# A change to a kernel

A Trainium2 kernel in raw Bass. Each change is traced through the code before it is run; then its result is given, and at the end why.

## The inputs

From the reference program:

~~~python
D_MODEL = 1024
BATCH = 1
SEQ = 512
DEPTH = 2
N_A = DEPTH // 2
N_B = DEPTH - N_A
EPS = 1e-6
D_FF = ((8 * D_MODEL + 3 * 256 - 1) // (3 * 256)) * 256
SSM_EXPAND = 2
D_INNER = SSM_EXPAND * D_MODEL
SSM_HEADDIM = 64
SSM_HEADS = D_INNER // SSM_HEADDIM
SSM_STATE = 128
SSM_GROUPS = 4
SSM_HPG = SSM_HEADS // SSM_GROUPS
CONV_W = 4
SSD_CHUNK = 256
D_XBC = D_INNER + 2 * SSM_GROUPS * SSM_STATE
D_SSM_IN = D_INNER + D_XBC + SSM_HEADS
NSA_HEADS = 16
NSA_KV_HEADS = 4
NSA_GROUP = NSA_HEADS // NSA_KV_HEADS
NSA_HEAD_DIM = 64
CMP_BLOCK = 32
CMP_STRIDE = 16
CMP_HIDDEN = 256
SEL_BLOCK = 64
N_SEL = 16
WINDOW = 512
Q_BLOCK = 128
N_BRANCH = 3
D_NSA_Q = NSA_HEADS * NSA_HEAD_DIM + NSA_HEADS * N_BRANCH
D_KV = 6 * NSA_KV_HEADS * NSA_HEAD_DIM
ROPE_THETA = 500000.0
ROT_DIMS = NSA_HEAD_DIM // 4
DEPTH_2 = 1
CHUNK = 64
GDN_HEADS = 4
GDN_HEAD_DIM = 128
GDN_WIDTH = GDN_HEADS * GDN_HEAD_DIM
GDN_CONV = 4
SB_HEADS = 8
SB_HEAD_DIM = 64
SB_WIDTH = SB_HEADS * SB_HEAD_DIM
def setup_inputs(seed=0):
    out = dict(first_inputs(seed))
    for name, value in second_inputs(seed + 1).items():
        if name != "x":
            out[name + "_2"] = value
    return out
def setup_inputs(seed=0):
    import zlib
    import numpy as np
    out = dict(_drawn_inputs(seed))
    spreads = {}
    factors = {'cmp_pos_k': 6.69,
     'norm_mix_pre_2': 4.022,
     'gdn_norm_w_2': 59.022,
     'norm_mix_post_2': 19.195,
     'norm_ffn_pre_2': 54.252,
     'norm_ffn_post_2': 103.796}
    for name, (base, spread) in spreads.items():
        noise = np.random.default_rng([zlib.crc32(name.encode()), seed]).standard_normal(out[name].shape)
        drawn = base * np.exp(spread * noise) if base else spread * noise
        out[name] = __import__('jax').numpy.asarray(drawn.astype(out[name].dtype))
    for name, factor in factors.items():
        out[name] = (out[name] * factor).astype(out[name].dtype)
    return out
~~~

## The kernel

This version passes the check below. Parts that the changes do not touch are left out, as marked.

~~~python
from contextlib import ExitStack, contextmanager
import numpy as np
import concourse.bass as bass
from concourse import mybir
ALU = mybir.AluOpType
ACT = mybir.ActivationFunctionType
AX = mybir.AxisListType
F32 = mybir.dt.float32
F32R = mybir.dt.float32r
P = 128
T = 512
D = 1024
KC = D // P
TT = T // P
EPS = 1e-6
D_FF, D_INNER, SSM_HEADS, SSM_GROUPS = 2816, 2048, 32, 4
# ... lines 17 to 22 left out
def swiglu_units(layer):
    w_in, w_out, groups = f"ffn_w_in.{layer}", f"ffn_w_out.{layer}", [(0, 8), (8, 8), (16, 6)]
    hidden = [[(w_in, 0, KC, c0 + (g0 + t) * P, P) for t in range(n) for c0 in (0, D_FF)] for g0, n in groups]
    outs = [[(w_out, g0, n, o * P, P) for o in range(KC)] for g0, n in groups]
    return hidden[0] + hidden[1] + outs[0] + hidden[2] + outs[1] + outs[2]
def relu2_units():
    hidden = [[("w_ff1_2.0", 0, KC, (8 * g + t) * P, P) for t in range(8)] for g in range(4)]
    outs = [[("w_ff2_2.0", 8 * g, 8, o * P, P) for o in range(KC)] for g in range(4)]
    return hidden[0] + hidden[1] + outs[0] + hidden[2] + outs[1] + hidden[3] + outs[2] + outs[3]
def unit_list():
    units, at = [], {}
    def part(name, more):
        at[name] = len(units)
# ... lines 36 to 40 left out
    part("ssm_out", [("ssm_w_out.0", 8 * g, 8, o * P, P) for g in range(2) for o in range(KC)])
    part("ffn0", swiglu_units(0))
# ... lines 43 to 61 left out
    return units, at
COLS = {}
def column_list():
# ... lines 65 to 67 left out
    cols += [(n, 8) for n in ("pre_mix0", "post_mix0", "pre_ffn0", "post_ffn0", "pre_mix1", "post_mix1",
# ... lines 69 to 71 left out
    at = 0
    for name, w in cols:
        COLS[name] = (at, w)
        at += w
    return at
# ... lines 77 to 93 left out
def loop(eng, count, links, per):
    with eng.Fori(0, count) as i:
        start = links.n if links else 0
        if links:
            links.more = i * per
        yield i
    if links:
        assert links.n - start == per, (links.n - start, per)
        links.n, links.more = start + count * per, 0
def build(nc, dram):
    units, at = unit_list()
    NU = len(units)
    with ExitStack() as ctx:
# ... lines 107 to 120 left out
        mod = sbuf("mod", 112)
# ... lines 122 to 146 left out
        mod_ready, mod_used, mod_summed, mod_reduced, mod_done = (
            sem("mod_ready"), sem("mod_used"), sem("mod_summed"), sem("mod_reduced"), sem("mod_done"))
# ... lines 149 to 151 left out
        v_link, a_link = sem("v_link"), sem("a_link")
# ... lines 153 to 156 left out
        for n, (name, w) in enumerate([("pre_mix0", 8), *((f"ssm{g}", 4) for g in range(4)), ("post_mix0", 0),
                                       ("pre_ffn0", 8), ("post_ffn0", 0), ("pre_mix1", 8), ("post_mix1", 0),
# ... lines 159 to 163 left out
        splits, k = {}, 0
        for name, w in (("h_mix0", 8), ("ssm", 16), ("h_ffn0", 8), ("ffn0", 22), ("h_kv", 8), ("h_mix1", 8),
# ... lines 166 to 169 left out
        outputs, k = {}, 0
        for name, w in (("ssm", 16), ("ffn0", 24), ("o", 8), ("ffn1", 24), ("out2", 8), ("ffn2", 32)):
            outputs[name] = k
            k += w
        posts = {n: i for i, n in enumerate(("post_mix0", "post_ffn0", "post_mix1", "post_ffn1", "post_mix2",
                                             "post_ffn2"))}
        resid = {"mix0": 0, "ffn0": 8, "mix1": 16, "ffn1": 24, "mix2": 32, "ffn2": 40}
        def sa0(k0):
            return sum(w for name, w in (("ffn0", 22), ("ffn1", 22), ("ffn2", 32)) if splits[name] < k0)
# ... lines 179 to 183 left out
        def load_unit(sp, i, j, wait=True):
# ... lines 185 to 187 left out
        def prep(act, u, i=0):
            s = u % SLOTS
            if u >= NU:
                return
            act.wait_ge(raw_ready[s], i * 16 + 16 * (u // SLOTS + 1))
            if u >= SLOTS:
                act.wait_ge(unit_done, i * SLOTS + u - SLOTS + 1)
            act.activation(w_hi[s][:, :], raw[s][:, :], ACT.Identity).then_inc(hi_done, 1)
# ... lines 196 to 201 left out
        def product(pe, u, hi, lo, i=0, out=None, m=P, blocks=range(KC), src=0, inc=True):
            s = u % SLOTS
            out = G[u % 2] if out is None else out
# ... lines 205 to 228 left out
        def mod_load(act, g, i=0):
            g = i + g
            act.wait_ge(mod_used, g)
            act.dma_start(mod_w[:, :], dram["modw"][bass.ds(g * P, P), :]).then_inc(mod_ready, 16)
# ... lines 233 to 250 left out
        def mod_sum(v, link, g, i=0):
            g = i + g
            src = mod_w[:, :]
            v.wait_ge(mod_ready, g * 16 - 112)
            v.wait_ge(mod_reduced, g)
            link(v.tensor_scalar(mod_acc[:, :], src[:, 0:MODW], csil[:, 0:1], None, ALU.mult))
            for k in range(1, KC):
                ins = v.scalar_tensor_tensor(mod_acc[:, :], src[:, k * MODW:(k + 1) * MODW], csil[:, k:k + 1],
                                             mod_acc[:, :], ALU.mult, ALU.add)
                if k < KC - 1:
                    link(ins)
            ins.then_inc(mod_used, 1)
        def mod_reduce(pe, g, i=0):
            g = i + g
            pe.wait_ge(mod_used, g + 1)
            for b in range(2):
                ins = pe.matmul(modp[:, bass.ds(g * 2 + b, 1)] if not isinstance(g, int) else modp[:, 2 * g + b:2 * g + b + 1],
                                mod_acc[:, b * P:(b + 1) * P], ones1, start=True, stop=True)
            ins.then_inc(mod_reduced, 1)
        def mod_bias(v, g0, n, count):
            v.wait_ge(mod_reduced, count)
            b0 = COLS["mod_b0"][0]
            v.tensor_tensor(mod[:, 2 * g0:2 * (g0 + n)], modp[:, 2 * g0:2 * (g0 + n)],
                            cols[:, b0 + 2 * g0:b0 + 2 * (g0 + n)], ALU.add).then_inc(mod_done, 1)
# ... lines 275 to 346 left out
        def part_low(v, k, dst, i, hi=None):
            hi = u_hi[u_lo.index(dst)] if hi is None else hi
# ... lines 349 to 386 left out
        def residual_vector(v, link, name, gate, nth):
            n, q0 = norms[name]
            gate_times_gain(v, link, name, gate, nth) if gate is not None else link(v.tensor_copy(amul[:, :], col(name, n=8)))
            stat_diag(v, link, n)
            v.wait_ge(rb_done, n + 1)
            for i in range(KC):
                c = slice(i * T, (i + 1) * T)
                link(v.scalar_tensor_tensor(y[:, c], y[:, c], amul[:, i:i + 1], NRM[:, :], ALU.mult, ALU.mult))
                v.tensor_tensor(x[:, c], x[:, c], y[:, c], ALU.add).then_inc(x_done, 1)
        def pre_scalar(act, name, xs, k0, bcol):
            n, q0 = norms[name]
            for i in range(KC):
                act.wait_ge(x_done, xs + i + 1)
                stat_square(act, q0 + i, x[:, i * T:(i + 1) * T])
            stat_root(act, n, q0 + KC, D)
            h_scalar(act, k0, bcol, 0)
        def ffn_steps(groups, per):
            steps, u = [], 0
            order = [("H", 0), ("H", 1), ("O", 0)]
            for g in range(2, len(groups)):
                order += [("H", g), ("O", g - 1)]
            order.append(("O", len(groups) - 1))
            for kind, g in order:
                steps.append((kind, g, groups[g], u))
# ... lines 411 to 417 stand in the diff
                u1, m0 = u0 + du, mod_at(mods, hidden, outs)
                if kind == "H":
                    body = SLOTS // per
                    if outs:
                        pe.wait_ge(yo_done, y0 + outs)
                    def step(j, i=0, started=0):
                        for e in range(started, per):
                            u = u1 + j * per + e
                            if per == 2:
                                pe.wait_ge(sa_done if e == 0 else tn_done,
                                           i * body + (k0 + hidden + j if e else sa0(k0) + hidden + j + 1))
                            else:
                                pe.wait_ge(sa_done, i * body + sa0(k0) + hidden + j)
                            product(pe, u, h_hi, h_lo, i)
                        if mods is not None:
                            mod_reduce(pe, m0 + j, i * body)
                    if g == 0:
                        product_pair(pe, u1, h_hi, h_lo, k0 - KC)
                        if per == 2:
                            step(0, started=2)
                        for j in range(2 // per, body):
                            step(j)
                        with loop(pe, n // body - 1, None, 0) as i:
                            for j in range(body, 2 * body):
                                step(j, i)
                    else:
                        with loop(pe, n // body, None, 0) as i:
                            for j in range(body):
                                step(j, i)
                    hidden += n
                else:
                    pe.wait_ge(hl_done, k0 + sum(groups[:g + 1]))
                    pe.wait_ge(tn_done, k0 + hidden)
                    pe.wait_ge(sa_done, sa0(k0) + hidden + 1)
                    with loop(pe, 2, None, 0) as i:
# ... lines 453 to 460 stand in the diff
            for kind, g, n, du in ffn_steps(groups, per):
                u1, m0 = u0 + du, mod_at(mods, hidden, outs)
                if kind == "H":
                    body = SLOTS // per
                    with loop(act, n // body, None, 0) as i:
                        for j in range(body):
                            if mods is not None:
                                mod_load(act, m0 + j, i * body)
                            for e in range(per):
                                prep(act, u1 + j * per + e + 2, i)
                            k = k0 + hidden + j
                            unit_ready(act, u1 + j * per, i)
                            s = slice((k % 2) * T, (k % 2 + 1) * T)
                            act.activation(sq[:, s], G[(u1 + j * per) % 2][:, :],
                                           ACT.Silu if per == 2 else ACT.Relu).then_inc(sa_done, 1)
                            act.wait_ge(tn_done, i * body + k + 1)
                            act.activation(u_hi[g % 2][:, bass.ds(i * (body * T) + j * T, T)], tn[:, s],
                                           ACT.Identity).then_inc(hh_done, 1)
                    hidden += n
                else:
                    if g == len(groups) - 1:
                        for j in range(KC):
                            prep(act, u1 + j + 2)
                            if j >= 2:
                                post_square(act, name, j - 2, y0 + outs)
                        for j in range(KC - 2, KC):
                            post_square(act, name, j, y0 + outs)
# ... lines 488 to 495 stand in the diff
            hidden = outs = 0
            for kind, g, n, du in ffn_steps(groups, per):
                u1, m0 = u0 + du, mod_at(mods, hidden, outs)
                if kind == "H":
                    body = SLOTS // per
                    with loop(v, n // body, link, 7 * body if mods is not None else 0) as i:
                        for j in range(body):
                            if mods is not None:
                                mod_sum(v, link, m0 + j, i * body)
                            k = k0 + hidden + j
                            s = slice((k % 2) * T, (k % 2 + 1) * T)
                            v.wait_ge(sa_done, i * body + sa0(k0) + hidden + j + 2)
                            v.wait_ge(hl_done, i * body + k - 1)
                            if per == 2:
                                unit_ready(v, u1 + j * per + 1, i)
                                v.tensor_tensor(tn[:, s], sq[:, s], G[(u1 + 1) % 2][:, :], ALU.mult).then_inc(tn_done, 1)
                            else:
                                v.tensor_tensor(tn[:, s], sq[:, s], sq[:, s], ALU.mult).then_inc(tn_done, 1)
                            v.wait_ge(hh_done, i * body + k + 1)
                            d = bass.ds(i * (body * T) + j * T, T)
                            v.tensor_tensor(u_lo[g % 2][:, d], tn[:, s], u_hi[g % 2][:, d].bitcast(F32),
                                            ALU.subtract).then_inc(hl_done, 1)
                    hidden += n
                elif g == len(groups) - 1:
                    for j in range(KC):
                        add_output(v, u1 + j, 0, y[:, j * T:(j + 1) * T], False)
                        if j >= 2:
# ... lines 523 to 532 stand in the diff
        u_hi, u_lo = [], []
        for i in range(2):
            u_hi.append(sbuf(f"u_hi{i}", KC * T, F32R, scope=ffn))
            u_lo.append(sbuf(f"u_lo{i}", KC * T, F32R, scope=ffn))
        y = sbuf("y", KC * T, scope=ffn)
        ffn.close()
        first = ctx.enter_context(ExitStack())
        mod_first = [sbuf(f"mod_first{g}", KC * MODW, scope=first) for g in range(8)]
        first.close()
        mod_first_ready = [sem(f"mod_first_ready{g}") for g in range(8)]
        att = ctx.enter_context(ExitStack())
        h1_hi, h1_lo = u_hi[0], u_lo[0]
        sbuf("att_below", 2 * KC * T, scope=att)
        ksel, kwin = sbuf("ksel", 2 * T, scope=att), sbuf("kwin", 2 * T, scope=att)
        vsel, vwin = sbuf("vsel", 2 * T, scope=att), sbuf("vwin", 2 * T, scope=att)
        rope = sbuf("rope", 2 * T, scope=att)
        kcmp, vcmp = sbuf("kcmp", 2 * NCMP, scope=att), sbuf("vcmp", 256, scope=att, parts=NCMP)
        hid = sbuf("hid", 4 * 124, scope=att)
# ... lines 551 to 574 left out
        uk, ug, uq, uo = at["kv"], at["gates"], at["q"], at["o"]
# ... lines 576 to 646 left out
        def nsa_kv_scalar(act, link):
            act.dma_start(cw1[:, :], dram["cw1"][0:P, :]).then_inc(w1_ready, 16)
            k0 = splits["h_mix1"]
            for t in range(12):
                prep(act, uk + t + 2)
# ... lines 652 to 666 left out
            prep(act, ug + 2)
# ... lines 668 to 719 left out
        def nsa_tensor(pe):
# ... lines 721 to 779 left out
            for o in range(KC):
                if o == 0:
                    pe.wait_ge(ol_done, 8)
                if o >= 2:
                    pe.wait_ge(yo_done, outputs["o"] + o - 1)
                product(pe, uo + o, h_hi, h_lo)
        def nsa_scalar(act, link):
            def query(t):
                prep(act, uq + t + 2)
# ... lines 789 to 819 left out
            for o in range(KC):
                prep(act, uo + o + 2)
                if o >= 2:
                    post_square(act, "post_mix1", o - 2, outputs["o"])
            for o in range(KC - 2, KC):
                post_square(act, "post_mix1", o, outputs["o"])
# ... lines 826 to 916 left out
        uG, uH, uA = at["gdn"], at["gdn_gate"], at["gdn_ab"]
# ... lines 918 to 1036 left out
        def gdn_scalar(act, link):
            for t in range(17):
                prep(act, uG + t + 2)
# ... lines 1040 to 1210 left out
        uS = at["sb"]
# ... lines 1212 to 1267 left out
        def sb_scalar(act, link):
            for t in range(12):
                prep(act, uS + t + 2)
# ... lines 1271 to 1343 left out
        uC = at["sc"]
# ... lines 1345 to 1353 left out
        def sc_scalar(act):
            k0 = splits["sc"]
            for t in range(4):
                for e in range(3):
                    prep(act, uC + 3 * t + e + 2)
# ... lines 1359 to 1383 left out
        uM, uO2 = at["mix"], at["out2"]
        def mix_tensor(pe):
# ... lines 1386 to 1399 left out
            for o in range(KC):
                if o == 0:
                    pe.wait_ge(sg_done, 24)
                if o >= 2:
                    pe.wait_ge(yo_done, outputs["out2"] + o - 1)
                product(pe, uO2 + o, u_hi[0], u_lo[0])
        def mix_scalar(act):
            k0 = splits["mix2"]
            for o in range(KC):
                for b in range(3):
                    n = 3 * o + b
                    prep(act, uM + 5 * o + b + 2)
# ... lines 1412 to 1415 left out
                prep(act, uM + 5 * o + 5)
                prep(act, uM + 5 * o + 6)
                part_high(act, k0 + o, u_hi[0], o)
            for o in range(KC):
                prep(act, uO2 + o + 2)
                if o >= 2:
                    post_square(act, "post_mix2", o - 2, outputs["out2"])
            for o in range(KC - 2, KC):
                post_square(act, "post_mix2", o, outputs["out2"])
# ... lines 1425 to 1465 left out
        ub, ux = at["ssm_bc"], at["ssm_xz"]
        def conv(v, link, src, out, name, i0, taps, bias, fin, dyn=None):
            def w(k):
                a = COLS[name][0] + k
                if dyn is None:
                    return cols[:, a + taps * i0:a + taps * i0 + 1]
                return cols[:, bass.ds(dyn * taps + a, 1)]
            if bias is None:
# ... lines 1474 to 1482 left out
        def ssm_tensor(pe):
            product_pair(pe, 0, h_hi, h_lo, 0, m=(SSM_HEADS, P))
            for t in range(8):
# ... lines 1486 to 1492 left out
                if t in (3, 7):
                    mod_reduce(pe, 8 + t // 4)
# ... lines 1495 to 1510 left out
            def pair(i, j, last=False):
# ... lines 1512 to 1516 left out
                pe.wait_ge(cs_done, t + 9)
                pe.wait_ge(xdt_done, t + 1)
                for s in range(TT):
                    ins = pe.transpose(B4[:, s * P:(s + 1) * P], xss[:, j * T + s * P:j * T + (s + 1) * P], ident)
                ins.then_inc(xt_mm, 1)
                pe.wait_ge(xdt_done, t + 2)
                pe.wait_ge(m_done, t * 2 + 2)
                pe.wait_ge(y_done, t + 1)
                pe.wait_ge(cb_done, 16)
                for s, (o, w) in enumerate(SEG):
                    for hh in range(2):
                        ins = pe.matmul(Y[j][64 * hh:64 * hh + 64, s * P:T],
                                        xdt[j][:, s * P + 64 * hh:s * P + 64 * hh + 64],
                                        seg[:, hh * 1280 + o:hh * 1280 + o + w],
                                        start=(s == 0), stop=(s == 3))
                        if s == TT - 1:
                            ins.then_inc(y_mm, 1)
# ... lines 1534 to 1540 stand in the diff
            with loop(pe, 7, None, 0) as i:
                for j in range(2):
                    pair(i, j)
            pair(7, 0)
            pair(7, 1, last=True)
            def sums(g):
                stat_sums(pe, *norms[f"ssm{g}"], 4)
            def back(g):
                stat_back(pe, norms[f"ssm{g}"][0], (tn_done, splits["ssm"] + 4 * g))
            sums(0)
            back(0)
            sums(1)
            back(1)
            sums(2)
            for o in range(2 * KC):
                g = o // KC
                pe.wait_ge(hl_done, splits["ssm"] + KC * (g + 1))
# ... lines 1558 to 1563 stand in the diff
                    sums(3)
                if o == 2:
                    back(3)
        def ssm_scalar(act, link):
            prep(act, 2)
            act.activation(nega[0:32, 0:1], col("a_log", parts=32), ACT.Exp).then_inc(dt_a, 1)
            act.wait_ge(dt_v, 2)
            act.activation(dts[:, T:2 * T], dts[:, T:2 * T], ACT.Exp, scale=-1.0).then_inc(dt_a, 1)
            act.wait_ge(dt_a, 2)
            act.activation(dts[:, T:2 * T], dts[:, T:2 * T], ACT.Ln, bias=1.0).then_inc(dt_a, 1)
            act.wait_ge(dt_v, 6)
            act.dma_start(dram["acs"], dts[:, 2 * T:3 * T]).then_inc(acs_out, 16)
            for t in range(8):
                prep(act, ub + t + 2)
                if t in (0, 4):
                    mod_load(act, 8 + t // 4)
                act.wait_ge(conv_done, t + 1)
                act.activation(bc[:, t * T:(t + 1) * T], cv[:, (t % 2) * T:(t % 2 + 1) * T], ACT.Silu).then_inc(cs_done, 1)
            act.wait_ge(acs_out, 16)
            act.wait_ge(cb_mm, 16)
            with loop(act, 8, None, 0) as i:
                for j in range(2):
                    t = i * 2 + j
# ... lines 1587 to 1593 stand in the diff
                    act.wait_ge(y_done, t + 1)
                    act.activation(xss[:, j * T:(j + 1) * T], cv[:, j * T:(j + 1) * T], ACT.Silu).then_inc(cs_done, 1)
                    for hh in range(2):
                        act.wait_ge(seg_done, t * 2 + hh + 2)
                        sg = seg[:, hh * 1280:(hh + 1) * 1280]
                        act.activation(sg, sg, ACT.Exp).then_inc(exp_done, 1)
                    unit_ready(act, ux + 2 * j + 1, i)
                    act.activation(zs[:, j * T:(j + 1) * T], G[(ux + 1) % 2][:, :], ACT.Silu).then_inc(zs_done, 1)
            act.wait_ge(y2_done, XS_TILES + 1)
            for g in range(SSM_GROUPS):
                n, q0 = norms[f"ssm{g}"]
                for k in range(4):
                    stat_square(act, q0 + k, ybuf[:, (4 * g + k) * T:(4 * g + k + 1) * T])
                stat_root(act, n, q0 + 4, 512)
                if g >= 2:
                    prep(act, at["ssm_out"] + 2 * g - 2)
                for k in range(4 * g, 4 * g + 4):
# ... lines 1611 to 1618 stand in the diff
                post_square(act, "post_mix0", o, KC)
        def ssm_vector(v, link):
            unit_ready(v, 0)
            v.tensor_scalar(dts[:, 0:T], G[0][0:32, :], col("dt_bias", parts=32), None, ALU.add).then_inc(dt_v, 1)
            v.wait_ge(dt_v, 1)
            v.scalar_tensor_tensor(dts[:, T:2 * T], dts[:, 0:T], -1.0, dts[:, 0:T], ALU.mult, ALU.max).then_inc(dt_v, 1)
            v.wait_ge(dt_a, 1)
            v.tensor_scalar(nega[0:32, 1:2], nega[0:32, 0:1], -1.0, None, ALU.mult).then_inc(dt_v, 1)
            v.wait_ge(dt_a, 3)
            v.scalar_tensor_tensor(dts[:, T:2 * T], dts[:, 0:T], 0.0, dts[:, T:2 * T], ALU.max, ALU.add).then_inc(dt_v, 1)
            v.wait_ge(dt_v, 4)
            v.tensor_scalar(dts[:, 0:T], dts[:, T:2 * T], nega[0:32, 1:2], None, ALU.mult).then_inc(dt_v, 1)
            v.wait_ge(dt_v, 5)
            v.tensor_tensor_scan(dts[:, 2 * T:3 * T], const_row_ones, dts[:, 0:T], 0.0, ALU.mult, ALU.add).then_inc(dt_v, 1)
            for t in range(8):
                u = ub + t
                unit_ready(v, u)
                if t >= 2:
                    v.wait_ge(cs_done, t - 1)
                conv(v, link, G[u % 2][:, :], cv[:, (t % 2) * T:(t % 2 + 1) * T], "conv_w", 16 + t, 4,
                     col("conv_b", 16 + t), conv_done)
                if t in (2, 6):
                    mod_sum(v, link, 8 + t // 4)
            v.wait_ge(dt_t, 2)
            v.tensor_copy(dtok[:, :], B4[:, 0:P]).then_inc(dt_v, 1)
            v.tensor_copy(atok[:, :], B4[:, P:2 * P]).then_inc(dt_v, 1)
            for g in range(SSM_GROUPS):
                for s, (o, w) in enumerate(SEG):
                    v.wait_ge(cb_mm, 4 * g + s + 1)
                    src = (B5, B6, B4, NRM)[s][:, 0:w]
                    a = g * 1280 + o
                    ins = v.tensor_tensor(cbm[:, a:a + P], src[:, 0:P], cst("tri"), ALU.mult)
                    if w > P:
                        ins = v.tensor_copy(cbm[:, a + P:a + w], src[:, P:w])
# ... lines 1653 to 1659 stand in the diff
                    v.wait_ge(cs_done, t + 7)
                    src = G[ux % 2][:, :]
                    conv(v, link, src, cv[:, j * T:(j + 1) * T], "conv_w", 0, 4,
                         cols[:, bass.ds(t + COLS["conv_b"][0], 1)], conv_done, dyn=t)
                    v.wait_ge(acs_in, t * 16 + 16)
                    for hh in range(2):
                        v.wait_ge(y_mm, t * 2 + hh) if (j or hh) else v.wait_ge(y_mm, t * 2 + 1)
                        for s, (o, w) in enumerate(SEG):
                            ins = v.tensor_scalar(seg[:, hh * 1280 + o:hh * 1280 + o + w],
                                                  acsb[:, j * 2 * T + hh * T + s * P:j * 2 * T + (hh + 1) * T],
                                                  atok[:, bass.ds(t * 2 + (s * 32 + hh), 1)], 0.0,
                                                  ALU.subtract, ALU.min)
                        ins.then_inc(seg_done, 1)
                    for hh in range(2):
                        v.wait_ge(exp_done, t * 2 + hh + 1)
                        sg = seg[:, hh * 1280:(hh + 1) * 1280]
                        v.tensor_tensor(sg, sg, cbm[:, bass.ds((i // 2) * 1280, 1280)], ALU.mult).then_inc(m_done, 1)
                    v.wait_ge(xt_mm, t + 1)
                    if j:
                        v.wait_ge(y_mm, t * 2 - 1)
                    else:
                        v.wait_ge(y_mm, t * 2 + 1)
                    v.tensor_tensor(xdt[j][:, :].rearrange("p (s h d) -> p s h d", s=TT, h=2),
# ... lines 1683 to 1689 stand in the diff
                    v.scalar_tensor_tensor(cv[:, j * T:(j + 1) * T], xss[:, j * T:(j + 1) * T],
                                           cols[:, bass.ds(t + COLS["ssm_d"][0], 1)], (B5, B6)[j][:, :],
                                           ALU.mult, ALU.add).then_inc(y_done, 1)
                    v.wait_ge(y_done, t + 2)
                    v.wait_ge(zs_done, t + 2)
                    v.tensor_tensor(ybuf[:, bass.ds(t * T, T)], cv[:, j * T:(j + 1) * T], zs[:, j * T:(j + 1) * T],
                                    ALU.mult).then_inc(y2_done, 1)
            def output(o):
                add_output(v, at["ssm_out"] + o, o, y[:, (o % KC) * T:(o % KC + 1) * T], o < KC)
            for g in range(SSM_GROUPS):
                n, q0 = norms[f"ssm{g}"]
                stat_diag(v, link, n)
                if g == 2:
                    output(0)
                if g == 3:
                    output(2)
                v.wait_ge(rb_done, n + 1)
                for k in range(4 * g, 4 * g + 4):
                    kk = splits["ssm"] + k
                    full_ready(v, kk)
                    v.scalar_tensor_tensor(tn[:, (kk % 2) * T:(kk % 2 + 1) * T], ybuf[:, k * T:(k + 1) * T],
                                           col("ssm_norm", k), NRM[:, :], ALU.mult, ALU.mult).then_inc(tn_done, 1)
                    part_low(v, kk, u_lo[k // 8], k % 8)
                if g == 2:
# ... lines 1714 to 1719 stand in the diff
        block = ctx.enter_context(nc.Block())
        @block.sync
        def _(sp):
            sp.dma_start(cols[:, :], dram["cols"]).then_inc(cols_ready, 16)
            sp.dma_start(x[:, :].rearrange("p (k t) -> p k t", k=KC), dram["x"]).then_inc(x_loaded, 16)
            sp.dma_start(const[:, :], dram["const"]).then_inc(loaded, 16)
            for j in range(SLOTS):
                load_unit(sp, 0, j, wait=False)
            full = NU // SLOTS
            with sp.Fori(1, full) as i:
                for j in range(SLOTS):
                    load_unit(sp, i, j)
            for u in range(full * SLOTS, NU):
                load_unit(sp, u // SLOTS, u % SLOTS)
            sp.wait_ge(x_done, 6 * KC)
            sp.dma_start(dram["out"], x[:, :]).then_inc(out_done, 16)
            sp.wait_ge(out_done, 16)
# ... lines 1737 to 1745 left out
        @block.scalar
        def _(act):
            link = Links(act, a_link)
            for ahead in (zs_done, sa_done):
                act.sem_inc(ahead, 1)
            for g in range(8):
                mod_first_load(act, g)
            act.wait_ge(cols_ready, 16)
            act.activation(csil[:, :], col("c", n=8), ACT.Silu).then_inc(S("c_done"), 1)
            act.wait_ge(x_loaded, 16)
            for q in range(KC):
                stat_square(act, q, x[:, q * T:(q + 1) * T])
            stat_root(act, 0, KC, D)
            prep(act, 0)
            prep(act, 1)
            act.wait_ge(mod_done, 1)
            h_scalar(act, 0, modcol(0), 0)
# ... lines 1763 to 1769 stand in the diff
            nsa_kv_scalar(act, link)
            nsa_scalar(act, link)
            residual_scalar(act, "post_mix1")
            pre_scalar(act, "pre_ffn1", resid["mix1"], splits["h_ffn1"], modcol(88))
            ffn_scalar(act, at["ffn1"], [8, 8, 6], 2, splits["ffn1"], outputs["ffn1"], "post_ffn1")
            residual_scalar(act, "post_ffn1")
            zero = lambda i: col("zero", i)
            pre_scalar(act, "pre_mix2", resid["ffn1"], splits["h_mix2"], zero)
            gdn_scalar(act, link)
            sb_scalar(act, link)
            sc_scalar(act)
            mix_scalar(act)
            residual_scalar(act, "post_mix2")
            pre_scalar(act, "pre_ffn2", resid["mix2"], splits["h_ffn2"], zero)
            ffn_scalar(act, at["ffn2"], [8, 8, 8, 8], 1, splits["ffn2"], outputs["ffn2"], "post_ffn2")
            residual_scalar(act, "post_ffn2")
        @block.vector
        def _(v):
            link = Links(v, v_link)
            for ahead in (xdt_done, y_done, seg_done, y2_done):
                v.sem_inc(ahead, 1)
            v.wait_ge(cols_ready, 16)
            v.wait_ge(S("c_done"), 1)
            for g in range(8):
                mod_first_sum(v, link, g)
                if g == 6:
                    v.wait_ge(loaded, 16)
                    stat_diag(v, link, 0)
            mod_bias(v, 0, 8, 8)
# ... lines 1799 to 1811 stand in the diff
            h_vector(v, norms["pre_mix1"][0], splits["h_kv"], modcol(48))
            nsa_kv_vector(v, link)
            nsa_vector(v, link)
            residual_vector(v, link, "post_mix1", 80, 3)
            one_plus_scale(v, link, "pre_ffn1", 96, 3)
            stat_diag(v, link, norms["pre_ffn1"][0])
            h_vector(v, norms["pre_ffn1"][0], splits["h_ffn1"], modcol(88))
            ffn_vector(v, link, at["ffn1"], [8, 8, 6], 2, splits["ffn1"], outputs["ffn1"], "post_ffn1")
            residual_vector(v, link, "post_ffn1", 104, 3)
            zero = lambda i: col("zero", i)
            link(v.tensor_copy(amul[:, :], col("pre_mix2", n=8)))
            stat_diag(v, link, norms["pre_mix2"][0])
            h_vector(v, norms["pre_mix2"][0], splits["h_mix2"], zero)
            gdn_vector(v, link)
            sb_vector(v, link)
            sc_vector(v, link)
            mix_vector(v, link)
            residual_vector(v, link, "post_mix2", None, 0)
            link(v.tensor_copy(amul[:, :], col("pre_ffn2", n=8)))
            stat_diag(v, link, norms["pre_ffn2"][0])
            h_vector(v, norms["pre_ffn2"][0], splits["h_ffn2"], zero)
            ffn_vector(v, link, at["ffn2"], [8, 8, 8, 8], 1, splits["ffn2"], outputs["ffn2"], "post_ffn2")
            residual_vector(v, link, "post_ffn2", None, 0)
        @block.tensor
        def _(pe):
            pe.sem_inc(y_mm, 1)
            pe.wait_ge(cols_ready, 16)
            for g in range(8):
                if g == 3:
                    stat_sums(pe, 0, 0, KC)
                if g == 7:
                    pe.wait_ge(loaded, 16)
                    stat_back(pe, 0)
                mod_first_reduce(pe, g)
            ssm_tensor(pe)
            residual_tensor(pe, "post_mix0", (tn_done, splits["h_ffn0"]))
# ... lines 1848 to 1854 stand in the diff
            stat_back(pe, n, (x_done, 2 * KC))
            nsa_kv_tensor(pe)
            nsa_tensor(pe)
            residual_tensor(pe, "post_mix1", (ol_done, 8))
            n, q0 = norms["pre_ffn1"]
            stat_sums(pe, n, q0, KC)
            stat_back(pe, n, (x_done, 3 * KC))
            ffn_tensor(pe, at["ffn1"], [8, 8, 6], 2, splits["ffn1"], outputs["ffn1"])
            residual_tensor(pe, "post_ffn1", (tn_done, splits["h_mix2"]))
            n, q0 = norms["pre_mix2"]
            stat_sums(pe, n, q0, KC)
            stat_back(pe, n, (x_done, 4 * KC))
            gdn_tensor(pe)
            sb_tensor(pe)
            sc_tensor(pe)
            mix_tensor(pe)
            residual_tensor(pe, "post_mix2", (br_done, 24))
# ... lines 1872 to 1874 left out
            ffn_tensor(pe, at["ffn2"], [8, 8, 8, 8], 1, splits["ffn2"], outputs["ffn2"])
            residual_tensor(pe, "post_ffn2", (tn_done, splits["ffn2"]))
def kernel(**inputs):
# ... lines 1878 to 1893 left out
    units, at = unit_list()
# ... lines 1895 to 1977 left out
~~~

## The check

Each version is built for the chip and then run in the instruction-level simulator with its race detector on. The run must end, and the outputs must be finite and agree with the reference within bounds. A version can fail by a data race, a semaphore race, a deadlock, NaN or inf, wrong values, a read of memory that it has not written, or a refusal by the build. The simulator fills memory that was never written with NaN and refuses most reads of bytes that still belong to an earlier tile.

## Change 1, to the kernel above

~~~diff
--- before.py
+++ after.py
@@ -411,7 +411,9 @@
                 u += groups[g] * per if kind == "H" else KC
             return steps
         def mod_at(mods, hidden, outs):
-            return None if mods is None else mods + hidden + outs // 2
+            return None if mods is None else mods + hidden + outs
+        def output_mods(mods, g):
+            return 0 if mods is None or g > 1 else (4, 3)[g]
         def ffn_tensor(pe, u0, groups, per, k0, y0, mods=None):
             hidden = outs = 0
             for kind, g, n, du in ffn_steps(groups, per):
@@ -453,8 +455,8 @@
                         for j in range(4):
                             pe.wait_ge(yo_done, i * 4 + y0 + outs + j - 1)
                             product(pe, u1 + j, u_hi[g % 2], u_lo[g % 2], i, blocks=range(n))
-                            if mods is not None and g < 2 and j % 2:
-                                mod_reduce(pe, m0 + j // 2, i * 2)
+                            if j < output_mods(mods, g):
+                                mod_reduce(pe, m0 + j, i * output_mods(mods, g))
                     outs += KC
         def ffn_scalar(act, u0, groups, per, k0, y0, name, mods=None):
             hidden = outs = 0
@@ -488,8 +490,8 @@
                     else:
                         with loop(act, 2, None, 0) as i:
                             for j in range(4):
-                                if mods is not None and g < 2 and j % 2 == 0:
-                                    mod_load(act, m0 + j // 2, i * 2)
+                                if j < output_mods(mods, g):
+                                    mod_load(act, m0 + j, i * output_mods(mods, g))
                                 prep(act, u1 + j + 2, i)
                     outs += KC
         def ffn_vector(v, link, u0, groups, per, k0, y0, name, mods=None):
@@ -523,10 +525,10 @@
                             post_sum(v, name, j - 1)
                     outs += KC
                 else:
-                    with loop(v, 2, link, 14 if mods is not None and g < 2 else 0) as i:
+                    with loop(v, 2, link, 7 * output_mods(mods, g)) as i:
                         for j in range(4):
-                            if mods is not None and g < 2 and j % 2:
-                                mod_sum(v, link, m0 + j // 2, i * 2)
+                            if j < output_mods(mods, g):
+                                mod_sum(v, link, m0 + j, i * output_mods(mods, g))
                             add_output(v, u1 + j, 0, y[:, bass.ds(i * (4 * T) + j * T, T)], g == 0, i)
                     outs += KC
         ffn = ctx.enter_context(ExitStack())
@@ -1534,7 +1536,6 @@
                 if not last:
                     pe.wait_ge(zs_done, t + 2)
                     product(pe, u + 1, h_hi, h_lo, i)
-                mod_reduce(pe, 10 + j, i * 2)
             pe.wait_ge(conv_done, 8)
             product(pe, ux, h_hi, h_lo)
             product(pe, ux + 1, h_hi, h_lo)
@@ -1558,6 +1559,8 @@
                 if o >= 2:
                     pe.wait_ge(yo_done, o - 1)
                 product(pe, at["ssm_out"] + o, u_hi[g], u_lo[g])
+                if 3 <= o < 13:
+                    mod_reduce(pe, 7 + o)
                 if o == 0:
                     back(2)
                 if o == 1:
@@ -1587,7 +1590,6 @@
                     act.wait_ge(seg_done, t * 2 + 1)
                     act.dma_start(acsb[:, j * 2 * T:(j + 1) * 2 * T].rearrange("p (h t) -> p h t", h=2),
                                   dram["acs"][bass.ds(t * 2, 2), :].unsqueeze(0).to_broadcast([P, 2, T])).then_inc(acs_in, 16)
-                    mod_load(act, 10 + j, i * 2)
                     prep(act, ux + 2 * j + 2, i)
                     prep(act, ux + 2 * j + 3, i)
                     act.wait_ge(conv_done, t + 9)
@@ -1611,8 +1613,11 @@
                     part_high(act, splits["ssm"] + k, u_hi[k // 8], k % 8)
                 if g >= 2:
                     prep(act, at["ssm_out"] + 2 * g - 1)
-            for o in range(4, 2 * KC):
-                prep(act, at["ssm_out"] + o + 2)
+            for o in range(3, 2 * KC):
+                if o < 13:
+                    mod_load(act, 7 + o)
+                if o >= 4:
+                    prep(act, at["ssm_out"] + o + 2)
                 if o >= KC + 2:
                     post_square(act, "post_mix0", o - KC - 2, KC)
             for o in range(KC - 2, KC):
@@ -1653,7 +1658,7 @@
                     ins.then_inc(cb_done, 1)
             v.wait_ge(dt_v, 8)
             v.wait_ge(cb_done, 16)
-            with loop(v, 8, link, 2 * (7 + 3)) as i:
+            with loop(v, 8, link, 2 * 3) as i:
                 for j in range(2):
                     t = i * 2 + j
                     unit_ready(v, ux + 2 * j, i)
@@ -1683,7 +1688,6 @@
                                     B4[:, :].rearrange("p (s h d) -> p s h d", s=TT, h=2),
                                     dtok[:, :].rearrange("p (s h) -> p s h", s=TT)[:, :, bass.ds(t * 2, 2)]
                                     .unsqueeze(3).to_broadcast([P, TT, 2, 64]), ALU.mult).then_inc(xdt_done, 1)
-                    mod_sum(v, link, 10 + j, i * 2)
                     v.wait_ge(y_mm, t * 2 + 3)
                     v.wait_ge(cs_done, t + 9)
                     v.wait_ge(y2_done, t + 1)
@@ -1714,6 +1718,8 @@
                     output(1)
             for o in range(3, 2 * KC):
                 output(o)
+                if o < 13:
+                    mod_sum(v, link, 7 + o)
                 if o >= KC + 2:
                     post_sum(v, "post_mix0", o - KC - 1)
         const_row_ones = cst("onesf", parts=32, w=1).to_broadcast([32, T])
@@ -1763,7 +1769,7 @@
             ssm_scalar(act, link)
             residual_scalar(act, "post_mix0")
             pre_scalar(act, "pre_ffn0", resid["mix0"], splits["h_ffn0"], modcol(24))
-            ffn_scalar(act, at["ffn0"], [8, 8, 6], 2, splits["ffn0"], outputs["ffn0"], "post_ffn0", 26)
+            ffn_scalar(act, at["ffn0"], [8, 8, 6], 2, splits["ffn0"], outputs["ffn0"], "post_ffn0", 20)
             nsa_load(act)
             residual_scalar(act, "post_ffn0")
             pre_scalar(act, "pre_mix1", resid["ffn0"], splits["h_kv"], modcol(48))
@@ -1799,13 +1805,13 @@
             one_plus_scale(v, link, "pre_mix0", 8, 1)
             h_vector(v, 0, 0, modcol(0))
             ssm_vector(v, link)
-            mod_bias(v, 8, 16, 26)
+            mod_bias(v, 8, 12, 20)
             residual_vector(v, link, "post_mix0", 16, 2)
             one_plus_scale(v, link, "pre_ffn0", 32, 2)
             stat_diag(v, link, norms["pre_ffn0"][0])
             h_vector(v, norms["pre_ffn0"][0], splits["h_ffn0"], modcol(24))
-            ffn_vector(v, link, at["ffn0"], [8, 8, 6], 2, splits["ffn0"], outputs["ffn0"], "post_ffn0", 26)
-            mod_bias(v, 24, 32, 56)
+            ffn_vector(v, link, at["ffn0"], [8, 8, 6], 2, splits["ffn0"], outputs["ffn0"], "post_ffn0", 20)
+            mod_bias(v, 20, 36, 56)
             residual_vector(v, link, "post_ffn0", 40, 2)
             one_plus_scale(v, link, "kv_norm", 56, 3)
             stat_diag(v, link, norms["pre_mix1"][0])
@@ -1848,7 +1854,7 @@
             n, q0 = norms["pre_ffn0"]
             stat_sums(pe, n, q0, KC)
             stat_back(pe, n, (x_done, KC))
-            ffn_tensor(pe, at["ffn0"], [8, 8, 6], 2, splits["ffn0"], outputs["ffn0"], 26)
+            ffn_tensor(pe, at["ffn0"], [8, 8, 6], 2, splits["ffn0"], outputs["ffn0"], 20)
             residual_tensor(pe, "post_ffn0", (tn_done, splits["h_kv"]))
             n, q0 = norms["pre_mix1"]
             stat_sums(pe, n, q0, KC)
~~~

### Trace

1. Hunks in order.
   - `mod_at` returns `mods + hidden + outs`. New `output_mods` gives 4 for g=0, 3 for g=1, else 0.
   - `ffn_tensor`, `ffn_scalar` and `ffn_vector`, O loops: `mod_reduce`, `mod_load` and `mod_sum` run for `j < output_mods`. The vector loop's link count becomes `7 * output_mods`.
   - `pair`: `mod_reduce(10 + j)` is removed. The ssm_out tensor loop gains `mod_reduce(7 + o)` for o = 3..12.
   - `ssm_scalar`: the pair loop loses `mod_load`. The output loop starts at 3 and gains `mod_load(7 + o)`.
   - `ssm_vector`: the pair loop loses `mod_sum` and its links become 6. The output loop gains `mod_sum(7 + o)`.
   - Calls: the ffn0 base goes 26 → 20, and the biases become (8,12,20) and (20,36,56).
   - Touched: mod_w, mod_acc, modp, mod, and mod_ready, mod_used, mod_reduced, mod_done, v_link.

2. Are all 56 groups covered once and in order? Groups 0..7 come first, then 8 and 9 at t = 0,4 (load), 2,6 (sum) and 3,7 (reduce). o = 3..12 gives 10..19. In ffn0 the order is H0, H1, O0, H2, O1, O2.
   - H0: m0=20, 20..27. H1: hidden=8, 28..35.
   - O0: hidden=16, outs=0, m0=36. Trips 0 and 1 give 36..39 and 40..43.
   - H2: hidden=16, outs=8, m0=44, 44..49.
   - O1: hidden=22, outs=8, m0=50. Trips give 50..52 and 53..55.
   - O2: nothing. The total is 56, with no gap.

3. Do the bias slices cover what is read before the next bias? `mod_bias(v, 8, 12, 20)` writes mod columns 16..39 after `mod_reduced` reaches 20. The readers before the end of ffn0 are gate 16..23, `modcol(24)` 24..31 and scale 32..39. The gate of post_ffn0 starts at 40 and is read after `mod_bias(v, 20, 36, 56)`, which writes 40..111. The boundary at 40 is exact. The number of mod_done increments is unchanged.

4. Link counts. `mod_sum` links the first `tensor_scalar` and k=1..6, which is 7. O0 has 4 calls, 28 = 7*4. O1 has 3, 21 = 7*3. Where `mods` is None the count is 0, as the body has no link. The pair loop declared 2*(7+3); with the sums gone it declares 2*3, the remainder. The assertion in `loop` holds.

5. Handshake in ssm_out. Quoted: `act.wait_ge(mod_used, g)`; `v.wait_ge(mod_ready, g * 16 - 112)` and `v.wait_ge(mod_reduced, g)`; `pe.wait_ge(mod_used, g + 1)`.
   - o=3, g=10: act waits mod_used 10, met by sum 9. The vector waits mod_ready 48, which is the third load since 8, and mod_reduced 10, met at t=7. PE waits mod_used 11.
   - o=12, g=19: the load waits mod_used 19 (sum 18 at o=11), and the sum waits mod_ready 192 and mod_reduced 19.
   Only one load is ever outstanding: load g waits for sum g-1, which waited for load g-1. The Trainium skill's DMA page warns that two DMAs in flight on one semaphore can satisfy a wait early; that cannot occur here. mod_acc is rewritten only after mod_reduced g, so PE has read it.

6. Can the three engines cycle in ssm_out? Before the act loop, units up to ssm_out+5 are prepared: 0 and 1 by the pair loop's lookahead, 2 and 3 at g=2, 4 and 5 at g=3. Iteration o then prepares o+2.
   - At act o, `mod_load(7+o)` needs `mod_sum(6+o)`, which follows `output(o-1)`. That needs product(o-1), whose unit is already prepared.
   - PE at o does product(o), then waits for `mod_sum(7+o)`, which follows `output(o)`. The vector needs only product(o) and the load at act o. No cycle.
   - The late part: at v o=10 the order is output(10), mod_sum(17), post_sum(1). If post_sum(1) needs post_square(1), that sits in act o=11 behind `mod_load(18)`, which waits mod_used 18. mod_sum(17) supplies this and precedes post_sum. The same shape holds at o=11: the sum stands before post_sum, so the load is released. Had the order been reversed it would lock; the printed order closes it.

7. Can the O loops of ffn0 lock? The vector does mod_sum before add_output.
   - O0 j=0: sum 36 waits mod_reduced 36, given by PE's last step of H1, and load 36, at act's O0 j=0. PE does product(u1), then waits mod_used 37. Satisfied.
   - j=1: load 37 waits mod_used 37. Sum 37 waits mod_reduced 37, after product 0. PE product 1 waits `yo_done` y0+0, met.
   - j=3: load 39 waits sum 38, which waits reduce 38 → PE j=1... correction in step 8.

8. Reduce g means mod_reduced reaches g+1. Sum 39 waits mod_reduced 39, given by reduce 38 at PE j=2. PE j=2 waits `yo_done` y0+1, i.e. add_output(0), which the vector did after sum 36. Load 39 precedes `prep(u1+5)` on act and needs sum 38, which waits reduce 37 at PE j=1. Products 1 and 2 use units prepared earlier, since prep runs two ahead. No cycle. Second trip j=0: load 40 needs sum 39, done at v j=3. In O1, j=3 has no mod work, and i=1, j=0 takes 53 after 52. H2's sum 44 waits mod_reduced 44, which reduce 43 supplies.

9. What waits went with the block removed from the pair loop?
   - PE lost a wait that followed xdt of t. B4 transposes still wait `xdt_done, t + 1`. Y matmuls wait `y_done, t + 1` and `m_done`. The second product waits `zs_done, t + 2`. The first product's waits are in lines left out, which the change does not alter.
   - Act lost mod_used. Does zs[j] now get overwritten while being read? Act waits `y_done, t + 1`, so the vector's op of t-1 is complete. That op followed `v.wait_ge(y2_done, t + 1)` at t-1, i.e. value t, so the product of t-2 has read zs[j]. The acsb DMA waits `seg_done, t * 2 + 1`. xss[j] is protected by the same y_done. Closed.
   - The vector lost its 7 links between xdt and the cv write. The cv write waits `cs_done, t + 9`, which implies that conv and Silu are complete; xdt shares no output with it. seg is rewritten only after y_mm, behind m_done.

10. Does a statistic write after the loop lean on `mod_reduce(25)`? `sums(0)` works on squares that act makes after `y2_done, XS_TILES + 1`, so the vector's reads of B4, B5 and B6 are over.

11. PSUM bank of modp: its allocation is left out. The Trainium skill's PSUM page says two engines in one bank and quadrant collide even at different addresses. During o=3..12 the vector reads G through add_output. G receives whole products next to mod_reduce in ffn already, and `start=True` comes only after the product group has ended. The norm reads of NRM by the vector precede output(3), and thus precede mod_sum(10), on which reduce 10 waits. Statistic reads for group 3 precede that also. mod_bias reads modp after count 20, while reduce 20 needs a later vector sum. Nothing printed collides.

12. Memory life: mod_w and mod_acc are live beside ybuf in the old pair loop and beside u_hi, u_lo and y in ffn0. The new interval uses those same buffers, so neither can be an alias of them. No allocation grows. Integer g takes the plain slice branch in `mod_reduce`, and the `i * 4` and `i * 3` forms take `bass.ds`. In those calls `i * 0` is never evaluated.

13. Weighing: no fault was met. The riskiest new access is `mod_load(act, 7 + o)` ahead of prep and post_square in the output loop. It is closed by `mod_sum(v, link, 7 + o)` standing before `post_sum`, and by units prepared two ahead. The rest of the risk lies in the unseen placement of modp and in the bodies of the helpers. The forecast is that the version passes.

Verdict before the run: it passes the check (chance of passing: 90 in 100).

### Result

The version failed with a data race.

~~~text
RaceCondition: Single-core race (core 0)
READ(mod) without proper synchronization with prior op WRITE(mod) which is DVE instruction #984, but this READ is only synchronized with DVE instructions through #981.
Prior Instruction I-5679 : DVE TensorTensor wait:S[mod_reduced]>=56 out=[dt.float32@mod_set+40:[[112, 128], [1, 72]]] in=[dt.float32@B7_set+40:[[512, 128], [1, 72]], dt.float32@cols_set+48:[[483, 128], [1, 72]]] op=AluOpType.add  update:S[mod_done]++1
Current Instruction I-5681 : DVE TensorTensor wait:S[mod_done]>=2 out=[dt.float32@amul_set:[[8, 128], [1, 8]]] in=[dt.float32@mod_set+40:[[112, 128], [1, 8]], dt.float32@cols_set+316:[[483, 128], [1, 8]]] op=AluOpType.mult  update:S[v_link]++1
~~~

## Trying a fix

The prior write is I-5679, which waits `mod_reduced` >= 56 and writes 72 columns from `mod` 40: this is `mod_bias(v, 20, 36, 56)`. The current read is I-5681, 8 columns from `mod` 40 into `amul`, waiting only `mod_done` >= 2: the gate of `residual_vector(v, link, "post_ffn0", 40, 2)`. The biases raise `mod_done` to 1, 2 and 3. Before the change the second covered columns 16..47, so 2 was enough. The call `mod_bias(v, 8, 12, 20)` now ends it at 39, and the gate belongs to the third. Program order on the vector engine does not complete that write. The repair can supply a wait for 3. The other printed readers agree: 16 and 32 ask for 2, and 56 onwards asks for 3. Widening the second bias would instead read groups not yet reduced.

~~~diff
--- before.py
+++ after.py
@@ -1813,5 +1813,5 @@
             ffn_vector(v, link, at["ffn0"], [8, 8, 6], 2, splits["ffn0"], outputs["ffn0"], "post_ffn0", 20)
             mod_bias(v, 20, 36, 56)
-            residual_vector(v, link, "post_ffn0", 40, 2)
+            residual_vector(v, link, "post_ffn0", 40, 3)
             one_plus_scale(v, link, "kv_norm", 56, 3)
             stat_diag(v, link, norms["pre_mix1"][0])
~~~

The gate read then waits for the increment attached to the bias that writes columns 40..111. That bias stands earlier in the same stream and depends on nothing after it, so the larger count cannot lock, and no link or semaphore total changes. The scalar engine's `modcol(48)` reads follow `x_done` of this residual, which also follows the third bias. What remains is a second fault in left-out helpers, hidden behind this stop; that seems unlikely. Chance of passing: 94 in 100.

The patched version passed the check.

The pass confirms that waiting for the third `mod_done` increment closes the race; the patched version was not run on a chip. It cures the fault with one count and gives up no part of the change. That the last argument is the count rests on the left-out `gate_times_gain`, though the message's wait bears it out. Widening the second bias and raising its count to match would lock instead, because `mod_reduce` of group 20 needs a `mod_sum` that stands later in the vector stream. No other printed reader needs mending.

## Why change 1 failed

By the message, program order on the Vector engine does not cover a read after a write: the read has to wait for the increment that its own writer posts, or for one ordered after that write, or stand behind an explicit drain. Before the change, the second bias wrote the gate's columns as well, so the count 2 named the right writer.

On a chip, the Trainium skill's VectorE page says the DRAIN does not make a same-engine read-after-write safe. The stale reads it measured were a `[P,1]` scalar operand and a tile's last 32 or so bf16 columns; this read takes the first 8 of 72 fp32 columns, so damage here is unclear and not run.

The trace in hindsight. Step 3 went wrong. It found that the gate of post_ffn0 starts at column 40 and "is read after `mod_bias(v, 20, 36, 56)`", then closed with "The boundary at 40 is exact. The number of mod_done increments is unchanged." It took issue order on the Vector queue for completion, and never compared the increment that covers column 40 with the count waited for. The total stayed at three, but the producer of columns 40..47 moved from the second increment to the third.

The printed call `residual_vector(v, link, "post_ffn0", 40, 2)`, whose parameter `nth` is passed on to `gate_times_gain`, stands near `one_plus_scale(v, link, "kv_norm", 56, 3)`, whose columns always came from the third bias. That contrast shows what the 2 means.

Recounted, the group coverage in step 2, the links in step 4 and the load and sum counts in steps 5 to 8 hold, except that step 7 has sum 38 wait for reduce 38; it waits for reduce 37, as step 8 corrects. Step 13's "no fault was met" falls with step 3.

To carry over. When a change moves the split between batches that signal one counting semaphore, list each reader's columns, find which increment now publishes them, and compare it with the count that reader waits for, on the same engine too.
